# A change to a kernel

A Trainium2 kernel in raw Bass. Each change is traced through the code before it is run; then its result is given, and at the end why.

## The inputs

From the reference program:

~~~python
D_MODEL = 1024
BATCH = 1
SEQ = 512
DEPTH = 2
DEC_BATCH = 8
DEC_SEQ = 1
PAST_LEN = 4096
PAGE_SIZE = 128
N_AB = (DEPTH + 1) // 2
N_C = DEPTH // 2
EPS = 1e-6
D_A = D_MODEL // 2
CONV_W = 31
H_B = 4
D_BV = D_MODEL // 2
D_BK = D_BV // 2
DK_B = D_BK // H_B
DV_B = D_BV // H_B
GATE_RANK = 16
GATE_TAU = 16.0
GLA_CHUNK = 64
D_IN_AB = 2 * D_A + 2 * D_BK + 2 * D_BV + GATE_RANK
H_C = 16
D_NOPE = 64
D_ROPE = 32
D_V = 64
R_Q = 384
R_KV = 256
D_IN_C = R_Q + R_KV + D_ROPE
ROPE_BASE = 10000.0
MLA_SCALE = (D_NOPE + D_ROPE) ** -0.5
Q_BLOCK = 128
H_P = 8
N_KEYS = 128
N_EXPERTS = N_KEYS * N_KEYS
D_KEY = 256
D_HALF = D_KEY // 2
TOPK = 16
PEER_BLOCK = 128
kernel_name = 'hybrid_conv_gla_mla_peer_step'
~~~

The reference program's inputs, by name, type and shape:

~~~text
x_prompt: float32 [1, 512, 1024]
x_sample: float32 [8, 1, 1024]
cache_ckv: float32 [1, 320, 128, 256]
cache_kpe: float32 [1, 320, 128, 32]
state_conv: float32 [1, 8, 30, 512]
state_gla: float32 [1, 8, 4, 64, 128]
page_table: int32 [8, 32]
ab_norm: float32 [1, 1024]
ab_w_in: float32 [1, 1024, 2576]
conv_w: float32 [1, 31, 512]
conv_b: float32 [1, 512]
conv_ln_g: float32 [1, 512]
conv_ln_b: float32 [1, 512]
gla_w_gate: float32 [1, 16, 256]
gla_b_gate: float32 [1, 256]
gla_head_g: float32 [1, 128]
ab_w_out: float32 [1, 1024, 1024]
c_norm: float32 [1, 1024]
c_w_in: float32 [1, 1024, 672]
c_q_norm: float32 [1, 384]
c_kv_norm: float32 [1, 256]
c_w_q_b: float32 [1, 384, 1536]
c_w_uk: float32 [1, 256, 16, 64]
c_w_uv: float32 [1, 256, 16, 64]
c_w_out: float32 [1, 1024, 1024]
ffn_norm: float32 [2, 1024]
peer_w_q: float32 [2, 1024, 2048]
peer_keys: float32 [2, 8, 2, 128, 128]
peer_u: float32 [2, 16384, 1024]
peer_v: float32 [2, 16384, 1024]
final_norm: float32 [1024]
~~~

## The kernel

This version passes the check below. Parts that the changes do not touch are left out, as marked.

~~~python
from contextlib import ExitStack
import numpy as np
import concourse.bass as bass
from concourse import mybir
F32 = mybir.dt.float32
I32 = mybir.dt.int32
U32 = mybir.dt.uint32
ALU = mybir.AluOpType
ACT = mybir.ActivationFunctionType
AX = mybir.AxisListType
D_MODEL, SEQ, DEC_BATCH, PAST_LEN, PAGE = 1024, 512, 8, 4096, 128
EPS = 1e-6
# ... lines 13 to 15 left out
H_C, D_NOPE, D_ROPE, D_V, R_Q, R_KV = 16, 64, 32, 64, 384, 256
D_IN_C = R_Q + R_KV + D_ROPE
ROPE_BASE = 10000.0
MLA_SCALE = (D_NOPE + D_ROPE) ** -0.5
H_P, N_KEYS, D_KEY, D_HALF, TOPK = 8, 128, 256, 128, 16
N_EXPERTS = N_KEYS * N_KEYS
KC = D_MODEL // 128
TOK = SEQ + DEC_BATCH
NT = SEQ // 128
PAD = CONV_W - 1
NEG_MASK = -1.0e30
LEVELS = 7
NP = PAST_LEN // PAGE
# ... lines 29 to 32 left out
def bc(ap, shape):
    return ap.to_broadcast(shape)
# ... lines 35 to 39 left out
    def sem(name):
        made.append(nc.alloc_semaphore(prefix + name))
        return made[-1]
# ... lines 43 to 58 left out
        def sb(name, shape, dt=F32):
            return ctx.enter_context(nc.sbuf_tensor("a_" + name, shape, dt))
        sem = signals(nc, ctx, "a_")
# ... lines 62 to 87 left out
        ones = sb("ones", [128, 128])
        eps = sb("eps", [128, 1])
        masks = sb("masks", [128, LEVELS + 1, 128], I32)
        own_seq = sb("own_seq", [DEC_BATCH, DEC_BATCH])
# ... lines 92 to 123 left out
        half = TOK // 2
# ... lines 125 to 138 left out
        consts, r_gained = sem("consts"), sem("r_gained")
# ... lines 140 to 152 left out
        o_ps, osq_ready, hms_ready, hroot_ready, b_ready, bT_ps, bT_ready = (
            sem("o_ps"), sem("osq_ready"), sem("hms_ready"), sem("hroot_ready"), sem("b_ready"), sem("bT_ps"), sem("bT_ready"))
# ... lines 155 to 642 left out
        def sb(name, shape, dt=F32):
            return ctx.enter_context(nc.sbuf_tensor(f"p{layer}_{name}", shape, dt))
        def psum(name, shape):
            return ctx.enter_context(nc.psum_tensor(f"p{layer}_{name}", shape, F32))
        sem = signals(nc, ctx, f"p{layer}_")
        rows = sb("rows", [128, RING, 2 * D_MODEL])
        w_q = sb("w_q", [128, KC, H_P * D_KEY])
        keysT = sb("keysT", [128, 2 * H_P * N_KEYS])
# ... lines 651 to 653 left out
        iota16 = sb("iota16", [128, TOPK])
        spread = sb("spread", [DEC_BATCH, 128])
        gatherT = sb("gatherT", [128, DEC_BATCH])
        own_k = sb("own_k", [128, TOPK])
# ... lines 658 to 684 left out
        smp = sb("smp", [DEC_BATCH, 2, H_P * TOPK])
# ... lines 686 to 694 left out
        turn = psum("turn", [128, D_MODEL])
        q_bank = psum("q_bank", [128, 512])
        s_bank = psum("s_bank", [128, 512])
        loaded, w_q_first, w_q_in, zeroed = sem("loaded"), sem("w_q_first"), sem("w_q_in"), sem("zeroed")
        sq_ready, root_ready, xn_ready, xT_ps, xT_ready, xcur_ready = (sem("sq_ready"), sem("root_ready"), sem("xn_ready"), sem("xT_ps"), sem("xT_ready"), sem("xcur_ready"))
        q_ps, q_ready, s_ps, s_ready, routed, rel_ready, ex_ready = (sem("q_ps"), sem("q_ready"), sem("s_ps"), sem("s_ready"), sem("routed"), sem("rel_ready"), sem("ex_ready"))
        qT_ps, qT_ready, looked = sem("qT_ps"), sem("qT_ready"), sem("looked")
        rt, inv_ready, gates_ready, gate_copied = sem("rt"), sem("inv_ready"), sem("gates_ready"), sem("gate_copied")
# ... lines 703 to 775 left out
            def exps(m, n):
                act.wait_ge(rel_ready, m + 1)
                nc.scalar.activation(ex[0:n, :], rel[0:n, :], ACT.Exp, accum_out=ex_sum[0:n, :]).then_inc(ex_ready, 1)
# ... lines 779 to 1061 left out
            def scores(m, h, n, first=False):
                if not first:
                    pe.wait_ge(s_ready, m)
                pe.wait_ge(qT_ready, m + 1)
                for c in range(2):
                    last = nc.tensor.matmul(s_bank[0:n, 128 * c:128 * c + 128], qT[:, c, 0:n], keysT[:, bass.ds((2 * h + c) * N_KEYS, N_KEYS)], start=True, stop=True)
                last.then_inc(s_ps, 1)
# ... lines 1069 to 1155 left out
def latent_projections(nc, w, out, ident, x_sb, smp):
    with ExitStack() as ctx:
        def sb(name, shape, dt=F32):
            return ctx.enter_context(nc.sbuf_tensor("c_" + name, shape, dt))
        sem = signals(nc, ctx, "c_")
# ... lines 1161 to 1163 left out
        w_uv = sb("w_uv", [128, 2, H_C * D_V])
# ... lines 1165 to 1168 left out
        cos2 = sb("cos2", [128, NT + 1, D_ROPE])
        sin2 = sb("sin2", [128, NT + 1, D_ROPE])
        eps = sb("eps", [128, 1])
        causal = sb("causal", [128, 128])
# ... lines 1173 to 1178 left out
        ckv = sb("ckv", [128, 2, R_KV])
        ckvT = sb("ckvT", [128, 2, 128])
# ... lines 1181 to 1192 left out
        sums = sb("sums", [128, H_C])
        oT = rot[:, :, :, :].rearrange("p b h d -> p (b h d)").rearrange("p (k n) -> p k n", k=KC)
        ps = [ctx.enter_context(nc.psum_tensor(f"c_ps{i}", [128, 1024], F32)) for i in range(4)]
        small_in, w_in_in, wqb_in, wuk_in, wout_in = sem("small_in"), sem("w_in_in"), sem("wqb_in"), sem("wuk_in"), sem("wout_in")
        consts, sq_ready, root_ready, dve_step, xs_ready, xT_ps, xT_ready, z_ps = (sem("consts"), sem("sq_ready"), sem("root_ready"), sem("dve_step"), sem("xs_ready"), sem("xT_ps"), sem("xT_ready"), sem("z_ps"))
        zsq_ready, zroot_ready, lat_ready, latT_ps, cqT_ready, ckvT_ready = (sem("zsq_ready"), sem("zroot_ready"), sem("lat_ready"), sem("latT_ps"), sem("cqT_ready"), sem("ckvT_ready"))
        q_ps, q_ready, k_ps, k_used, v_ps, v_ready, rope_ready, qT_ps, qT_act, qT_dve = (sem("q_ps"), sem("q_ready"), sem("k_ps"), sem("k_used"), sem("v_ps"), sem("v_ready"), sem("rope_ready"), sem("qT_ps"), sem("qT_act"), sem("qT_dve"))
        s_ps, max_ready, neg_ready, p_ready, pT_ps, pT_ready, o_ps, o_ready, oT_ps, oT_ready, y_ps, y_used = (sem(n) for n in (
# ... lines 1201 to 1205 left out
        def _(sp):
# ... lines 1207 to 1214 left out
            for t in range(NT + 1):
# ... lines 1216 to 1221 left out
                sp.dma_start(ckv_dst, ckv[0:n, t % 2, :]).then_inc(stores, 16)
                sp.dma_start(kpe_dst, kz[0:n, t % 2, 64:96]).then_inc(stores, 16)
                sp.wait_ge(stores, 32 * (t + 1))
        @block.gpsimd
# ... lines 1226 to 1231 stand in the diff
                n = rows_of(t)
                if t:
                    act.wait_ge(xs_ready, t)
                if t >= 2:
                    act.wait_ge(oT_ps, t - 1)
# ... lines 1237 to 1243 stand in the diff
                act.wait_ge(z_ps, t + 1)
                junk = q[0:n, :, :].rearrange("p h d -> p (h d)")
                nc.scalar.activation(junk[:, 512:512 + R_Q], ps[0][0:n, 0:R_Q], ACT.Square, scale=R_Q ** -0.5, accum_out=rstd2[0:n, 0:1])
                nc.scalar.activation(junk[:, 1024:1024 + R_KV], ps[0][0:n, 512:512 + R_KV], ACT.Square, scale=R_KV ** -0.5, accum_out=rstd2[0:n, 1:2]).then_inc(zsq_ready, 1)
                act.wait_ge(zsq_ready, t + 1)
                nc.scalar.activation(rstd2[0:n, :], rstd2[0:n, :], ACT.Sqrt, bias=eps[0:n, :]).then_inc(zroot_ready, 1)
# ... lines 1250 to 1270 left out
                for h in range(H_C):
# ... lines 1272 to 1277 left out
                    nc.scalar.activation(prob[:, i % 2, 0:keys], ps[0][:, 512 * (i % 2):512 * (i % 2) + keys], ACT.Exp, scale=MLA_SCALE,
                                         bias=nmax[:, 1, i % 2:i % 2 + 1], accum_out=sums[:, h:h + 1]).then_inc(p_ready, 1)
# ... lines 1280 to 1282 left out
        def _(dve):
# ... lines 1284 to 1288 left out
            def rotate(dst, src, n, heads, t, tmp):
                c = bc(cos2[0:n, t, :].unsqueeze(1), [n, heads, D_ROPE])
                nc.vector.tensor_tensor(tmp[0:n, 1, 0:heads, 0:16], src[:, :, 16:32], bc(sin2[0:n, t, 0:16].unsqueeze(1), [n, heads, 16]), ALU.mult)
                nc.vector.tensor_tensor(tmp[0:n, 1, 0:heads, 16:32], src[:, :, 0:16], bc(sin2[0:n, t, 16:32].unsqueeze(1), [n, heads, 16]), ALU.mult)
# ... lines 1293 to 1299 stand in the diff
                step(nc.vector.reciprocal(rstd[0:n, :], rstd[0:n, :]))
                nc.vector.tensor_scalar(xs[0:n, :], x_sb[0:n, t, :], rstd[0:n, :], None, ALU.mult).then_inc(xs_ready, 1)
            def turn_in(t):
                n = rows_of(t)
                dve.wait_ge(xT_ps, t + 1)
                nc.vector.tensor_tensor(xT[:, :, 0:n], ps[3][:, :].rearrange("p (k n) -> p k n", k=KC)[:, :, 0:n], bc(norm_col[:].unsqueeze(2), [128, KC, n]), ALU.mult).then_inc(xT_ready, 1)
            scale_rows(0)
            turn_in(0)
            for t in range(NT + 1):
# ... lines 1309 to 1319 left out
                if t:
                    dve.wait_ge(y_ps, t)
                    nc.vector.tensor_tensor(x_sb[:, t - 1, :], x_sb[:, t - 1, :], ps[2][:, :], ALU.add).then_inc(y_used, 1)
                dve.wait_ge(latT_ps, t + 1)
                nc.vector.tensor_tensor(cqT[:, :, 0:n], ps[3][:, 0:384].rearrange("p (c n) -> p c n", c=3)[:, :, 0:n], bc(qn_col[:].unsqueeze(2), [128, 3, n]), ALU.mult).then_inc(cqT_ready, 1)
                if t < NT:
                    dve.wait_ge(k_ps, t + 1)
                    nc.vector.tensor_copy(kT[0:64, 0:8, cols_of(t)], ps[3][0:64, :].rearrange("p (h n) -> p h n", h=8)).then_inc(k_used, 1)
                    nc.vector.tensor_copy(kT[0:64, 8:16, cols_of(t)], ps[2][0:64, :].rearrange("p (h n) -> p h n", h=8)).then_inc(k_used, 1)
# ... lines 1329 to 1335 stand in the diff
                    nc.vector.tensor_copy(smp["qp"][:], bc(q[0:n, :, 64:96].unsqueeze(2), [n, H_C, 4, D_ROPE]))
# ... lines 1337 to 1341 left out
                def turn_out(i):
                    dve.wait_ge(pT_ps, i + 1)
                    if i >= 2:
                        dve.wait_ge(o_ps, i - 1)
                    nc.vector.tensor_copy(probT[:, i % 2, 0:keys], ps[1][:, 512 * (i % 2):512 * (i % 2) + keys]).then_inc(pT_ready, 1)
# ... lines 1347 to 1367 left out
        def _(pe):
# ... lines 1369 to 1374 left out
            def project(t, part):
                n = rows_of(t)
                at, lo, hi = ((0, 0, R_Q), (512, R_Q, D_IN_C))[part]
# ... lines 1378 to 1387 left out
            for t in range(NT + 1):
# ... lines 1389 to 1426 left out
                def scores(h):
                    i = H_C * t + h
                    if h >= 2:
                        pe.wait_ge(p_ready, i - 1)
                    dst = ps[0][:, 512 * (i % 2):512 * (i % 2) + keys]
                    nc.tensor.matmul(dst, qT[:, h, :], kT[:, h, 0:keys], start=True, stop=False)
                    nc.tensor.matmul(dst[:, 128 * t:128 * t + 128], ident[:], causal[:], start=False, stop=True).then_inc(s_ps, 1)
                def turn(h):
# ... lines 1435 to 1441 left out
                def weighted(h):
                    i = H_C * t + h
                    pe.wait_ge(pT_ready, i + 1)
                    for b in range(t + 1):
                        last = nc.tensor.matmul(ps[2][:, 64 * h:64 * h + 64], probT[:, i % 2, 128 * b:128 * b + 128], v[:, b, 64 * h:64 * h + 64], start=(b == 0), stop=(b == t))
                    last.then_inc(o_ps, 1)
# ... lines 1448 to 1464 left out
                pe.wait_ge(wout_in, 16)
# ... lines 1466 to 1469 left out
def latent_sample(nc, w, ident, x_sb, smp):
    B, NQ = DEC_BATCH, 4
    BUFS = 3
# ... lines 1473 to 1491 stand in the diff
            return past[:, b % BUFS, slot // KEYS_8, at:at + n]
# ... lines 1493 to 1547 stand in the diff
                    pool.wait_ge(o_ps, b - BUFS + 1)
                for g in range(PIECES):
                    nc.gpsimd.indirect_dma_start(out=past[:, b % BUFS, g, :], out_offset=None, in_=w["cache_rows"],
                                                 in_offset=bass.IndirectOffsetOnAxis(ap=row_ids[:, PIECES * b + g:PIECES * b + g + 1], axis=0)
                                                 ).then_inc(past_in[b % BUFS][g], 16)
        @block.scalar
        def _(act):
            nc.scalar.copy(kp_self[:], smp["kpeT"][64:96, :]).then_inc(kps_ready, 1)
# ... lines 1556 to 1580 stand in the diff
        def _(dve):
            dve.wait_ge(table_in, 48)
# ... lines 1583 to 1651 stand in the diff
        def _(pe):
            pe.wait_ge(table_ready, 1)
            nc.tensor.matmul(m_bank[:, 256:256 + NB], spread[:], table_f[:], start=True, stop=True).then_inc(ids_ps, 1)
# ... lines 1655 to 1658 left out
            last.then_inc(qnT_ps, 1)
            for h in range(H_C):
# ... lines 1661 to 1772 stand in the diff
            last.then_inc(y_ps, 1)
# ... lines 1774 to 1780 stand in the diff
        gain = ctx.enter_context(nc.sbuf_tensor("f_gain", [128, D_MODEL], F32))
        eps = ctx.enter_context(nc.sbuf_tensor("f_eps", [128, 1], F32))
        sq = ctx.enter_context(nc.sbuf_tensor("f_sq", [128, D_MODEL], F32))
        rstd = ctx.enter_context(nc.sbuf_tensor("f_rstd", [128, NT + 1], F32))
        sem = signals(nc, ctx, "f_")
        gain_in, eps_set, sq_ready, root_ready, inv_ready, y_ready, y_out = (sem(n) for n in (
# ... lines 1787 to 1792 left out
        def _(sp):
            sp.dma_start(gain[:], w["final_norm"].unsqueeze(0).to_broadcast([128, D_MODEL])).then_inc(gain_in, 16)
            for t in range(NT + 1):
                sp.wait_ge(y_ready, t + 1)
                dst = out["y_prompt"][0, 128 * t:128 * t + 128, :] if t < NT else out["y_sample"][:, 0, :]
# ... lines 1798 to 1819 left out
def constants():
    p = np.arange(128)
    masks = np.zeros((128, LEVELS + 1, 128), np.int32)
# ... lines 1823 to 1829 left out
    inv = np.power(np.float32(ROPE_BASE), -np.arange(D_ROPE // 2, dtype=np.float32) / np.float32(D_ROPE // 2)).astype(np.float32)
    ang = (pos[:, :, None] * inv).astype(np.float32)
    cos, sin = np.cos(ang).astype(np.float32), np.sin(ang).astype(np.float32)
# ... lines 1833 to 1839 stand in the diff
            "gatherT": (p[:, None] // TOPK == np.arange(DEC_BATCH)[None, :]).astype(np.float32),
# ... lines 1841 to 1860 left out
def program(nc, w, out):
    with ExitStack() as ctx:
        ident = ctx.enter_context(nc.sbuf_tensor("ident", [128, 128], F32))
        x_sb = ctx.enter_context(nc.sbuf_tensor("x_sb", [128, NT + 1, D_MODEL], F32))
        x_in = ctx.enter_context(nc.semaphore("x_in"))
        with nc.Block() as block:
            @block.sync
            def _(sp):
                sp.dma_start(ident[:], w["ident"]).then_inc(x_in, 16)
                for t in range(NT):
                    sp.dma_start(x_sb[:, t, :], w["x_prompt"][0, 128 * t:128 * t + 128, :]).then_inc(x_in, 16)
                sp.dma_start(x_sb[0:DEC_BATCH, NT, :], w["x_sample"][:, 0, :]).then_inc(x_in, 16)
# ... lines 1873 to 1875 left out
        with ExitStack() as odd:
            smp = sample_buffers(nc, odd)
            latent_projections(nc, w, out, ident, x_sb, smp)
# ... lines 1879 to 1885 stand in the diff
         "new_conv_prompt": (1, 1, PAD, D_A), "new_conv_sample": (1, DEC_BATCH, PAD, D_A),
# ... lines 1887 to 1892 left out
    arrays.update((k, a) for k, a in constants().items() if k in _USED)
    arrays.update((k, f()) for k, f in laid_out({n: np.asarray(a) for n, a in inputs.items()}).items() if k in _USED)
# ... lines 1895 to 1900 left out
~~~

## The check

Each version is built for the chip and then run in the instruction-level simulator with its race detector on. The run must end, and the outputs must be finite and agree with the reference within bounds. A version can fail by a data race, a semaphore race, a deadlock, NaN or inf, wrong values, a read of memory that it has not written, or a refusal by the build. The simulator fills memory that was never written with NaN and refuses most reads of bytes that still belong to an earlier tile.

## Change 1, to the kernel above

~~~diff
--- before.py
+++ after.py
@@ -1226,6 +1226,7 @@
         def _(pool):
             nc.gpsimd.memset(eps[:], EPS).then_inc(consts, 1)
             nc.gpsimd.memset(kz[:], 0.0).then_inc(consts, 1)
+            nc.gpsimd.memset(smp["ckv"][:], 0.0).then_inc(consts, 1)
         @block.scalar
         def _(act):
             def mean_square(t):
@@ -1237,7 +1238,7 @@
                 nc.scalar.activation(o[0:n, :], x_sb[0:n, t, :], ACT.Square, scale=D_MODEL ** -0.5, accum_out=rstd[0:n, :]).then_inc(sq_ready, 1)
                 act.wait_ge(sq_ready, t + 1)
                 nc.scalar.activation(rstd[0:n, :], rstd[0:n, :], ACT.Sqrt, bias=eps[0:n, :]).then_inc(root_ready, 1)
-            act.wait_ge(consts, 2)
+            act.wait_ge(consts, 3)
             mean_square(0)
             for t in range(NT + 1):
                 n = rows_of(t)
@@ -1293,7 +1294,7 @@
                 step(nc.vector.tensor_tensor(tmp[0:n, 0, 0:heads, :], src, c, ALU.mult))
                 return nc.vector.tensor_tensor(dst, tmp[0:n, 0, 0:heads, :], tmp[0:n, 1, 0:heads, :], ALU.add)
             dve.wait_ge(small_in, 16 * N_SMALL)
-            dve.wait_ge(consts, 2)
+            dve.wait_ge(consts, 3)
             def scale_rows(t):
                 n = rows_of(t)
                 dve.wait_ge(root_ready, t + 1)
@@ -1329,7 +1330,7 @@
                 dve.wait_ge(q_ready, 2 * (t + 1))
                 if t == NT:
                     dve.wait_ge(lat_ready, NT + 1)
-                    nc.vector.tensor_copy(smp["ckv"][:], ckv[0:n, t % 2, :])
+                    nc.vector.tensor_copy(smp["ckv"][0:n], ckv[0:n, t % 2, :])
                     rotate(q[0:n, :, 64:96], q[0:n, :, 64:96], n, H_C, t, rot).then_inc(rope_ready, 1)
                     dve.wait_ge(rope_ready, t + 1)
                     nc.vector.tensor_copy(smp["qn"][:], q[0:n, :, 0:64])
@@ -1473,19 +1474,27 @@
     KEYS_8 = 8
     PIECES = NP // KEYS_8
     NB = B * PIECES
+    G = NP // NQ
+    M = 2 * H_C
+    KEYS = NQ * 128
+    TURNS = G + 2
+    CKV_BUFS = 6
     with ExitStack() as ctx:
         def sb(name, shape, dt=F32):
             return ctx.enter_context(nc.sbuf_tensor("d_" + name, shape, dt))
         sem = signals(nc, ctx, "d_")
-        w_ukT = sb("w_ukT", [128, H_C // 2, R_KV])
-        w_uv = sb("w_uv", [128, 2, H_C * D_V])
+        w_up = sb("w_up", [128, 2 * H_C * D_V])
+        w_ukT = w_up[:, :].rearrange("p (h r) -> p h r", h=H_C // 2)
+        w_uv = w_up[:, :].rearrange("p (c n) -> p c n", c=2)
         table = sb("table", [KEYS_8, NB], I32)
         table_f = sb("table_f", [KEYS_8, NB])
         spread = sb("spread", [KEYS_8, 128])
         part = sb("part", [128, 1])
         row_ids = sb("row_ids", [128, NB], I32)
         four = sb("four", [128, NQ])
-        ones = sb("ones", [128, 128])
+        fold = sb("fold", [128, 128])
+        fold_h = sb("fold_h", [128, H_C])
+        one = sb("one", [1, 1])
         past = sb("past", [128, BUFS, PIECES, KEYS_8 * (R_KV + D_ROPE)])
         def latent(b, slot, c=None):
             at, n = (R_KV * (slot % KEYS_8), R_KV) if c is None else (R_KV * (slot % KEYS_8) + 128 * c, 128)
@@ -1493,55 +1502,77 @@
         W_OUT_IN = (B - 3) % BUFS
         w_out = past[:, W_OUT_IN].rearrange("p s r -> p (s r)")[:, 0:KC * D_MODEL].rearrange("p (k n) -> p k n", k=KC)
         qnT = sb("qnT", [128, H_C // 2, B])
-        qlT = sb("qlT", [128, 2, B, H_C])
-        qpT = sb("qpT", [128, B, NQ, H_C])
-        qp_self = sb("qp_self", [32, B, H_C])
+        qlT = sb("qlT", [128, 2, B, M])
+        qpT = sb("qpT", [128, B, NQ, M])
+        qp_self = sb("qp_self", [32, B, M])
         kp_self = sb("kp_self", [32, B])
-        self_s = sb("self_s", [1, B * H_C])
-        self_row = sb("self_row", [1, B, R_KV])
-        ckvT = sb("ckvT", [128, 2, NQ * 2 * 128])
-        kpeT = sb("kpeT", [128, NP // NQ, 128])
-        sc = sb("sc", [128, 2, NP + 1, H_C])
-        m1 = sb("m1", [128, H_C])
-        mx = sb("mx", [H_C, 1])
-        dmx = sb("dmx", [H_C, H_C])
-        sums = sb("sums", [128, H_C])
-        inv = sb("inv", [H_C, 1])
-        o_n = sb("o_n", [H_C, R_KV])
+        self_s = sb("self_s", [128, B, B])
+        ckvT = sb("ckvT", [128, CKV_BUFS, 2, KEYS])
+        kpeT = sb("kpeT", [128, G, 128])
+        sc = sb("sc", [128, 2 * KEYS])
+        self_e = sb("self_e", [128, 128])
+        pT = sb("pT", [128, G, 128])
+        self_pT = sb("self_pT", [128, M])
+        m1 = sb("m1", [128, 2])
+        mx = sb("mx", [1, M])
+        nmx = sb("nmx", [1, 4, M])
+        nbias = sb("nbias", [128, 1])
+        sums = sb("sums", [128, 2])
+        total = sb("total", [128, 1])
+        inv = sb("inv", [128, 1])
+        o_n = sb("o_n", [128, R_KV])
         olT = sb("olT", [128, 2, H_C, B])
         oT = sb("oT", [128, KC, B])
         turn = [ctx.enter_context(nc.psum_tensor(f"d_turn{i}", [128, 1024], F32)) for i in range(2)]
-        s_bank = ctx.enter_context(nc.psum_tensor("d_s", [128, 512], F32))
+        s_bank = ctx.enter_context(nc.psum_tensor("d_s", [128, 2 * KEYS], F32))
         m_bank = ctx.enter_context(nc.psum_tensor("d_m", [128, 512], F32))
-        o_bank = [ctx.enter_context(nc.psum_tensor(f"d_o{i}", [128, 512], F32)) for i in range(2)]
-        loaded, wout_in, table_in, consts = sem("loaded"), sem("wout_in"), sem("table_in"), sem("consts")
+        o_bank = ctx.enter_context(nc.psum_tensor("d_o", [128, 2 * R_KV], F32))
+        m1_row, bias_col, total_cols = m_bank[0:1, 0:128], m_bank[:, 128:129], m_bank[:, 132:134]
+        fold_out, self_turned = m_bank[:, 192:192 + 2 * H_C], m_bank[:, 256:384]
+        def group(j):
+            return slice(M * j, M * j + M)
+        def buf(g):
+            return ckvT[:, g % CKV_BUFS]
+        loaded, uv_in, wout_in, table_in, consts = sem("loaded"), sem("uv_in"), sem("wout_in"), sem("table_in"), sem("consts")
         table_ready, ids_ps, ids_ready = sem("table_ready"), sem("ids_ps"), sem("ids_ready")
         past_in = [[sem(f"past_in{b}_{g}") for g in range(PIECES)] for b in range(BUFS)]
-        qnT_ps, qnT_ready, ql_ps, ql_ready, qp_ps, qp_ready, self_ps, self_ready, row_in, kps_ready = (sem(n) for n in (
-            "qnT_ps", "qnT_ready", "ql_ps", "ql_ready", "qp_ps", "qp_ready", "self_ps", "self_ready", "row_in", "kps_ready"))
-        kpeT_ps, kpeT_ready, turn_ps, turn_act, turn_dve, turn_used, sc_ready = (sem(n) for n in (
-            "kpeT_ps", "kpeT_ready", "turn_ps", "turn_act", "turn_dve", "turn_used", "sc_ready"))
-        self_put, m1_ready, m1T_ps, mx_ready, dmx_ready, mb_ps, rel_ready, p_ready, sum_ready, sumb_ps, inv_ready, o_ps, o_used, masked, olT_ps, olT_ready = (sem(n) for n in (
-            "self_put", "m1_ready", "m1T_ps", "mx_ready", "dmx_ready", "mb_ps", "rel_ready", "p_ready", "sum_ready", "sumb_ps", "inv_ready", "o_ps", "o_used", "masked", "olT_ps", "olT_ready"))
+        qnT_ps, qnT_ready, ql_ps, ql_ready, qp_ps, qp_ready, self_ps, self_ready, kps_ready = (sem(n) for n in (
+            "qnT_ps", "qnT_ready", "ql_ps", "ql_ready", "qp_ps", "qp_ready", "self_ps", "self_ready", "kps_ready"))
+        turn_ps, turn_act, turn_dve, s_ps = sem("turn_ps"), sem("turn_act"), sem("turn_dve"), sem("s_ps")
+        max_ready, m1_ready, m1T_ps, mx_ready, nmx_ready, bias_ps, bias_ready, e_ready, self_e_ready = (sem(n) for n in (
+            "max_ready", "m1_ready", "m1T_ps", "mx_ready", "nmx_ready", "bias_ps", "bias_ready", "e_ready", "self_e_ready"))
+        self_turn_ps, self_pT_ready, total_ps, total_ready, inv_ready, o_ps, o_used, fold_ps, olT_ready = (sem(n) for n in (
+            "self_turn_ps", "self_pT_ready", "total_ps", "total_ready", "inv_ready", "o_ps", "o_used", "fold_ps", "olT_ready"))
         oT_ps, oT_ready, y_ps, y_used = sem("oT_ps"), sem("oT_ready"), sem("y_ps"), sem("y_used")
         block = ctx.enter_context(nc.Block())
-        G = NP // NQ
-        RELATIVE_AT = 3
+        KPE, PT = 0, 7
+        GROUP_TURN = (1, 2, 3, 4, 5, 6, 8, 9)
+        def turn_count(i, b):
+            return TURNS * b + i + (b == 0 and i < PT)
+        def turned(i, b):
+            return (turn_act, TURNS // 2 * b + i // 2 + (b == 0 and i < PT)) if i % 2 else (turn_dve, TURNS // 2 * b + i // 2 + 1)
+        def weights_use(b):
+            return (PT, b + 1) if b + 1 < B else (0, B)
+        def weights_turned(b):
+            return turned(PT, b + 1) if b + 1 < B else (turn_act, TURNS // 2 * B)
         @block.sync
         def _(sp):
             sp.dma_start(table[:], w["page_cols"]).then_inc(table_in, 16)
             sp.dma_start(spread[:], w["spread"]).then_inc(table_in, 16)
             sp.dma_start(part[:], w["sixteenth"]).then_inc(table_in, 16)
-            sp.dma_start(w_ukT[:], w["w_ukT"]).then_inc(loaded, 16)
+            sp.dma_start(w_ukT, w["w_ukT"]).then_inc(loaded, 16)
             sp.dma_start(four[:], w["four"]).then_inc(loaded, 16)
-            sp.dma_start(self_row[:].rearrange("a b r -> a (b r)"), smp["ckv"][:]).then_inc(row_in, 16)
-            sp.dma_start(w_uv[:], w["c_w_uv"][0].rearrange("(k p) h n -> p k (h n)", p=128)).then_inc(wout_in, 16)
+            sp.dma_start(fold[:], w["fold"]).then_inc(loaded, 16)
+            sp.dma_start(fold_h[:], w["fold_h"]).then_inc(loaded, 16)
+            sp.wait_ge(ql_ps, 1)
+            sp.dma_start(w_uv, w["c_w_uv"][0].rearrange("(k p) h n -> p k (h n)", p=128)).then_inc(uv_in, 16)
             sp.wait_ge(o_ps, B - 2)
             sp.dma_start(w_out, w["c_w_out"][0].rearrange("(k p) n -> p k n", p=128)).then_inc(wout_in, 16)
         @block.gpsimd
         def _(pool):
-            nc.gpsimd.memset(ones[:], 1.0).then_inc(consts, 1)
-            nc.gpsimd.memset(sc[:, :, NP, :], NEG_MASK).then_inc(consts, 1)
+            nc.gpsimd.memset(one[:], 1.0).then_inc(consts, 1)
+            nc.gpsimd.memset(self_s[:], NEG_MASK).then_inc(consts, 1)
+            nc.gpsimd.memset(self_e[:], 0.0).then_inc(consts, 1)
             pool.wait_ge(ids_ready, 1)
             for b in range(B):
                 if b >= BUFS:
@@ -1556,25 +1587,40 @@
             act.wait_ge(qnT_ps, 1)
             nc.scalar.copy(qnT[:].rearrange("p h b -> p (h b)"), m_bank[:, 0:64]).then_inc(qnT_ready, 1)
             act.wait_ge(ql_ps, 1)
-            for odd in range(2):
-                nc.scalar.copy(qlT[:].rearrange("p c b (a o) -> p o c a b", o=2)[:, odd], turn[0][:, 512 * odd:512 * odd + 128].rearrange("p (c a b) -> p c a b", c=2, a=8)).then_inc(ql_ready, 1)
-            act.wait_ge(self_ps, 1)
-            nc.scalar.copy(self_s[:], m_bank[0:1, 0:B * H_C]).then_inc(self_ready, 1)
+            for twin in range(2):
+                for odd in range(2):
+                    nc.scalar.copy(qlT[:, :, :, H_C * twin:H_C * twin + H_C].rearrange("p c b (a o) -> p o c a b", o=2)[:, odd],
+                                   turn[0][:, 512 * odd:512 * odd + 128].rearrange("p (c a b) -> p c a b", c=2, a=8)).then_inc(ql_ready, 1)
+            act.wait_ge(consts, 3)
+            def page_out(b, g):
+                act.wait_ge(turn_ps, turn_count(GROUP_TURN[g], b))
+                nc.scalar.copy(buf(g).rearrange("p c n -> p (c n)"), turn[1][:, :]).then_inc(turn_act, 1)
             def exps(b):
-                act.wait_ge(rel_ready, b + 1)
-                nc.scalar.activation(sc[:, b % 2], sc[:, b % 2], ACT.Exp, scale=MLA_SCALE).then_inc(p_ready, 1)
+                act.wait_ge(bias_ps, b + 1)
+                nc.scalar.copy(nbias[:], bias_col).then_inc(bias_ready, 1)
+                act.wait_ge(bias_ready, b + 1)
+                if b:
+                    act.wait_ge(total_ps, b)
+                    act.wait_ge(self_turn_ps, b)
+                    act.wait_ge(turn_ps, turn_count(*weights_use(b - 1)))
+                nc.scalar.activation(sc[:], s_bank[:, :], ACT.Exp, bias=nbias[:], scale=MLA_SCALE, accum_out=sums[:, 0:1]).then_inc(e_ready, 1)
+                nc.scalar.activation(self_e[:, 0:B], self_s[:, b, :], ACT.Exp, bias=nbias[:], scale=MLA_SCALE, accum_out=sums[:, 1:2]).then_inc(self_e_ready, 1)
+            def weights_out(b):
+                act.wait_ge(turn_ps, turn_count(*weights_use(b)))
+                nc.scalar.copy(pT[:].rearrange("p g n -> p (g n)"), turn[1][:, :]).then_inc(turn_act, 1)
+                act.wait_ge(self_turn_ps, b + 1)
+                nc.scalar.copy(self_pT[:], self_turned[:, 0:M]).then_inc(self_pT_ready, 1)
             for b in range(B):
-                act.wait_ge(kpeT_ps, b + 1)
-                nc.scalar.copy(kpeT[:].rearrange("p g n -> p (g n)"), turn[0][:, :]).then_inc(kpeT_ready, 1)
-                for g in range(1, G, 2):
-                    i = b * G + g
-                    act.wait_ge(turn_ps, i + 1)
-                    if i >= 2:
-                        act.wait_ge(turn_used, i - 1)
-                    nc.scalar.copy(ckvT[:, i % 2, :], turn[1 - i % 2][:, :]).then_inc(turn_act, 1)
-                    if b and g == RELATIVE_AT:
-                        exps(b - 1)
+                page_out(b, 0)
+                page_out(b, 2)
+                if b:
+                    exps(b - 1)
+                page_out(b, 4)
+                if b:
+                    weights_out(b - 1)
+                page_out(b, 7)
             exps(B - 1)
+            weights_out(B - 1)
             act.wait_ge(oT_ps, 1)
             nc.scalar.copy(oT[:].rearrange("p k b -> p (k b)"), m_bank[:, 0:64]).then_inc(oT_ready, 1)
         @block.vector
@@ -1583,69 +1629,67 @@
             nc.vector.tensor_copy(table_f[:], table[:]).then_inc(table_ready, 1)
             dve.wait_ge(ids_ps, 1)
             nc.vector.tensor_scalar(row_ids[:], m_bank[:, 256:256 + NB], 128.0 / KEYS_8, part[:], ALU.mult, ALU.add).then_inc(ids_ready, 1)
-            dve.wait_ge(loaded, 32)
+            dve.wait_ge(loaded, 64)
             dve.wait_ge(qp_ps, 1)
             src = turn[1][:, 0:128].rearrange("p (h b) -> p b h", b=B)
-            nc.vector.tensor_copy(qp_self[:], src[0:32]).then_inc(qp_ready, 1)
-            nc.vector.tensor_tensor(qpT[:], bc(src.unsqueeze(2), [128, B, NQ, H_C]), bc(four[:].unsqueeze(1).unsqueeze(3), [128, B, NQ, H_C]), ALU.mult).then_inc(qp_ready, 1)
+            for twin in range(2):
+                at = slice(H_C * twin, H_C * twin + H_C)
+                nc.vector.tensor_copy(qp_self[:, :, at], src[0:32]).then_inc(qp_ready, 1)
+                nc.vector.tensor_tensor(qpT[:, :, :, at], bc(src.unsqueeze(2), [128, B, NQ, H_C]), bc(four[:].unsqueeze(1).unsqueeze(3), [128, B, NQ, H_C]), ALU.mult).then_inc(qp_ready, 1)
+            dve.wait_ge(consts, 3)
+            dve.wait_ge(self_ps, 1)
+            nc.vector.tensor_copy(self_s[0:M].rearrange("p a b -> p (a b)")[:, 0:B * B:B + 1], m_bank[0:M, 0:B]).then_inc(self_ready, 1)
             dve.wait_ge(self_ready, 1)
-            dve.wait_ge(consts, 2)
+            def rope_out(b):
+                dve.wait_ge(turn_ps, turn_count(KPE, b))
+                nc.vector.tensor_copy(kpeT[:].rearrange("p g n -> p (g n)"), turn[0][:, :]).then_inc(turn_dve, 1)
+            def page_out(b, g):
+                dve.wait_ge(turn_ps, turn_count(GROUP_TURN[g], b))
+                nc.vector.tensor_copy(buf(g).rearrange("p c n -> p (c n)"), turn[0][:, :]).then_inc(turn_dve, 1)
+            def partial_max(b):
+                dve.wait_ge(s_ps, 2 * (b + 1))
+                nc.vector.tensor_reduce(m1[:, 0:1], s_bank[:, :], AX.X, ALU.max).then_inc(max_ready, 1)
+                dve.wait_ge(max_ready, b + 1)
+                if b:
+                    dve.wait_ge(m1T_ps, b)
+                nc.vector.tensor_tensor(m1[:, 1:2], m1[:, 0:1], self_s[:, b, b:b + 1], ALU.max).then_inc(m1_ready, 1)
             def largest(b):
                 dve.wait_ge(m1T_ps, b + 1)
-                nc.vector.tensor_reduce(mx[:], m_bank[0:H_C, 0:128], AX.X, ALU.max).then_inc(mx_ready, 1)
+                nc.vector.tensor_reduce(mx[:], m1_row.rearrange("p (j h) -> p h j", j=4), AX.X, ALU.max).then_inc(mx_ready, 1)
                 dve.wait_ge(mx_ready, b + 1)
-                nc.vector.tensor_scalar(dmx[:], ident[0:H_C, 0:H_C], mx[:], None, ALU.mult).then_inc(dmx_ready, 1)
-            def relative(b):
-                dve.wait_ge(mb_ps, b + 1)
-                nc.vector.tensor_tensor(sc[:, b % 2], sc[:, b % 2], bc(m_bank[:, 256:256 + H_C].unsqueeze(1), [128, NP + 1, H_C]), ALU.subtract).then_inc(rel_ready, 1)
-            def partial_sums(b):
-                dve.wait_ge(p_ready, b + 1)
-                nc.vector.tensor_reduce(sums[:], sc[:, b % 2].rearrange("p g h -> p h g"), AX.X, ALU.add).then_inc(sum_ready, 1)
+                if b:
+                    dve.wait_ge(bias_ps, b)
+                nc.vector.tensor_scalar(nmx[:], bc(mx[:].unsqueeze(1), [1, 4, M]), -MLA_SCALE, None, ALU.mult).then_inc(nmx_ready, 1)
             def normed(b):
-                dve.wait_ge(sumb_ps, b + 1)
-                nc.vector.reciprocal(inv[:], m_bank[0:H_C, 288:289]).then_inc(inv_ready, 1)
+                dve.wait_ge(total_ps, b + 1)
+                nc.vector.tensor_reduce(total[:], total_cols, AX.X, ALU.add).then_inc(total_ready, 1)
+                dve.wait_ge(total_ready, b + 1)
+                nc.vector.reciprocal(inv[:], total[:]).then_inc(inv_ready, 1)
                 dve.wait_ge(inv_ready, b + 1)
                 dve.wait_ge(o_ps, b + 1)
-                nc.vector.tensor_scalar(o_n[:], o_bank[b % 2][0:H_C, 0:R_KV], inv[:], None, ALU.mult).then_inc(o_used, 1)
-            def turned_out(b):
-                dve.wait_ge(olT_ps, b + 1)
-                nc.vector.tensor_copy(olT[:, :, :, b], o_bank[b % 2][:, R_KV:R_KV + 2 * H_C].rearrange("p (c h) -> p c h", c=2)).then_inc(olT_ready, 1)
+                if b:
+                    dve.wait_ge(fold_ps, b)
+                nc.vector.tensor_scalar(o_n[:], o_bank[:, R_KV * (b % 2):R_KV * (b % 2) + R_KV], inv[:], None, ALU.mult).then_inc(o_used, 1)
+            def folded(b):
+                dve.wait_ge(fold_ps, b + 1)
+                nc.vector.tensor_copy(olT[:, :, :, b], fold_out.rearrange("p (c h) -> p c h", c=2)).then_inc(olT_ready, 1)
             for b in range(B):
-                for g in range(0, G, 2):
-                    i = b * G + g
-                    dve.wait_ge(turn_ps, i + 1)
-                    if i >= 2:
-                        dve.wait_ge(turn_used, i - 1)
-                    nc.vector.tensor_copy(ckvT[:, i % 2, :], turn[1 - i % 2][:, :]).then_inc(turn_dve, 1)
-                    if b and g == 0:
-                        largest(b - 1)
-                    if b and g == 2:
-                        relative(b - 1)
-                    if b >= 2 and g == 4:
-                        normed(b - 2)
-                    if b and g == 4:
-                        partial_sums(b - 1)
-                    if b >= 2 and g == 6:
-                        turned_out(b - 2)
-                dve.wait_ge(turn_used, G * (b + 1))
-                own = sc[:, b % 2]
+                rope_out(b)
+                page_out(b, 1)
+                if b:
+                    largest(b - 1)
                 if b >= 2:
-                    dve.wait_ge(o_ps, b - 1)
-                nc.vector.tensor_copy(own[:, 0:NP, :].rearrange("p g h -> p (g h)"), s_bank[:, :]).then_inc(sc_ready, 1)
-                if b >= 2:
-                    nc.vector.memset(own[:, NP, :], NEG_MASK).then_inc(masked, 1)
-                    dve.wait_ge(masked, b - 1)
-                nc.vector.tensor_copy(own[0:1, NP, :], self_s[:, H_C * b:H_C * b + H_C]).then_inc(self_put, 1)
-                dve.wait_ge(self_put, b + 1)
-                dve.wait_ge(sc_ready, b + 1)
-                nc.vector.tensor_reduce(m1[:], own.rearrange("p g h -> p h g"), AX.X, ALU.max).then_inc(m1_ready, 1)
+                    folded(b - 2)
+                page_out(b, 3)
+                page_out(b, 5)
+                page_out(b, 6)
+                if b:
+                    normed(b - 1)
+                partial_max(b)
             largest(B - 1)
-            relative(B - 1)
-            normed(B - 2)
-            partial_sums(B - 1)
-            turned_out(B - 2)
+            folded(B - 2)
             normed(B - 1)
-            turned_out(B - 1)
+            folded(B - 1)
             dve.wait_ge(y_ps, 1)
             nc.vector.tensor_tensor(x_sb[0:B, NT, :], x_sb[0:B, NT, :], turn[0][0:B, :], ALU.add).then_inc(y_used, 1)
         @block.tensor
@@ -1661,112 +1705,140 @@
                 last = nc.tensor.transpose(turn[1][:, 8 * h:8 * h + 8], smp["qp"][:, h].rearrange("p a d -> p (a d)"), ident[0:B, 0:B])
             last.then_inc(qp_ps, 1)
             pe.wait_ge(qnT_ready, 1)
-            pe.wait_ge(loaded, 32)
+            pe.wait_ge(loaded, 64)
             for h in range(H_C):
                 rows = slice(64 * (h % 2), 64 * (h % 2) + 64)
                 for c in range(2):
                     at = 512 * (h % 2) + 64 * c + 8 * (h // 2)
                     last = nc.tensor.matmul(turn[0][:, at:at + 8], w_ukT[rows, h // 2, 128 * c:128 * c + 128], qnT[rows, h // 2, :], start=True, stop=True)
             last.then_inc(ql_ps, 1)
-            pe.wait_ge(ql_ready, 2)
-            pe.wait_ge(qp_ready, 2)
+            pe.wait_ge(ql_ready, 4)
+            pe.wait_ge(qp_ready, 4)
             pe.wait_ge(kps_ready, 1)
             for b in range(B):
-                dst = m_bank[0:1, H_C * b:H_C * b + H_C]
+                dst = m_bank[0:M, b:b + 1]
                 for c in range(2):
-                    nc.tensor.matmul(dst, smp["ckvT"][:, c, b:b + 1], qlT[:, c, b, :], start=(c == 0), stop=False)
-                last = nc.tensor.matmul(dst, kp_self[:, b:b + 1], qp_self[:, b, :], start=False, stop=True)
+                    nc.tensor.matmul(dst, qlT[:, c, b, :], smp["ckvT"][:, c, b:b + 1], start=(c == 0), stop=False)
+                last = nc.tensor.matmul(dst, qp_self[:, b, :], kp_self[:, b:b + 1], start=False, stop=True)
             last.then_inc(self_ps, 1)
             pe.wait_ge(self_ready, 1)
-            pe.wait_ge(row_in, 16)
-            pe.wait_ge(consts, 1)
-            def spread_max(b):
-                pe.wait_ge(dmx_ready, b + 1)
-                nc.tensor.matmul(m_bank[:, 256:256 + H_C], ones[0:H_C, :], dmx[:], start=True, stop=True).then_inc(mb_ps, 1)
-            def turn_max(b):
-                pe.wait_ge(m1_ready, b + 1)
-                nc.tensor.transpose(m_bank[0:H_C, 0:128], m1[:], ident[:]).then_inc(m1T_ps, 1)
-            def weighted(b, first, end):
-                if first == 0:
-                    pe.wait_ge(p_ready, b + 1)
-                    if b >= 2:
-                        pe.wait_ge(olT_ready, b - 1)
-                for p in range(first, end):
-                    nc.tensor.matmul(o_bank[b % 2][0:H_C, 0:R_KV], sc[:, b % 2, p, :], latent(b, p), start=(p == 0), stop=False)
-                if end < NP:
-                    return
-                nc.tensor.matmul(o_bank[b % 2][0:H_C, 0:R_KV], sc[0:1, b % 2, NP, :], self_row[:, b, :], start=False, stop=True).then_inc(o_ps, 1)
-                pe.wait_ge(sum_ready, b + 1)
-                pe.wait_ge(rel_ready, min(b + 2, B))
-                nc.tensor.matmul(m_bank[0:H_C, 288:289], sums[:], ones[:, 0:1], start=True, stop=True).then_inc(sumb_ps, 1)
-            def turn_out(b):
-                pe.wait_ge(o_used, b + 1)
-                for c in range(2):
-                    last = nc.tensor.transpose(o_bank[b % 2][:, R_KV + H_C * c:R_KV + H_C * c + H_C], o_n[:, 128 * c:128 * c + 128], ident[0:H_C, 0:H_C])
-                last.then_inc(olT_ps, 1)
-            for b in range(B):
-                def turn_pages(g):
-                    i = b * G + g
-                    if g >= 1 or b:
-                        j = i - 2
-                        if g == 1:
-                            pe.wait_ge(kpeT_ready, b + 1)
-                        if j >= 0:
-                            pe.wait_ge(turn_act if j % 2 else turn_dve, j // 2 + 1)
-                    for p in range(NQ):
-                        for c in range(2):
-                            last = nc.tensor.transpose(turn[1 - i % 2][:, 256 * p + 128 * c:256 * p + 128 * c + 128], latent(b, NQ * g + p, c), ident[:])
-                    last.then_inc(turn_ps, 1)
-                def group_scores(g):
-                    i = b * G + g
-                    pe.wait_ge(turn_act if i % 2 else turn_dve, i // 2 + 1)
-                    at = NQ * H_C * g
-                    nc.tensor.matmul(s_bank[:, at:at + NQ * H_C], kpeT[:, g, :], qpT[:, b].rearrange("p a h -> p (a h)"), start=True, stop=False)
-                    for p in range(NQ):
-                        for c in range(2):
-                            last = nc.tensor.matmul(s_bank[:, at + H_C * p:at + H_C * p + H_C], ckvT[:, i % 2, 256 * p + 128 * c:256 * p + 128 * c + 128], qlT[:, c, b, :],
-                                                    start=False, stop=(c == 1 and p == NQ - 1))
-                    last.then_inc(turn_used, 1)
-                if b:
-                    pe.wait_ge(turn_act, b * G // 2)
+            pe.wait_ge(consts, 3)
+            def turn_free(i, b):
+                before = i - 4 if b == 0 and i == PT + 2 else i - 2
+                if before >= 0:
+                    pe.wait_ge(*turned(before, b))
+                elif b:
+                    pe.wait_ge(*turned(before + TURNS, b - 1))
+            def turn_rope(b):
+                turn_free(KPE, b)
                 for g in range(G):
                     if g % 2 == 0:
                         pe.wait_ge(past_in[b % BUFS][g // 2], 16 * (b // BUFS + 1))
-                    last = nc.tensor.transpose(turn[0][:, 128 * g:128 * g + 128], past[:, b % BUFS, g // 2, KEYS_8 * R_KV + 128 * (g % 2):KEYS_8 * R_KV + 128 * (g % 2) + 128], ident[:])
-                last.then_inc(kpeT_ps, 1)
-                turn_pages(0)
+                    at = KEYS_8 * R_KV + 128 * (g % 2)
+                    last = nc.tensor.transpose(turn[0][:, 128 * g:128 * g + 128], past[:, b % BUFS, g // 2, at:at + 128], ident[:])
+                last.then_inc(turn_ps, 1)
+            def turn_pages(b, g):
+                i = GROUP_TURN[g]
+                turn_free(i, b)
+                for c in range(2):
+                    for a in range(NQ):
+                        last = nc.tensor.transpose(turn[i % 2][:, KEYS * c + 128 * a:KEYS * c + 128 * a + 128], latent(b, NQ * g + a, c), ident[:])
+                last.then_inc(turn_ps, 1)
+            def scores(b, half):
+                for g in range(4 * half, 4 * half + 4):
+                    pe.wait_ge(*turned(GROUP_TURN[g], b))
+                pe.wait_ge(*turned(KPE, b))
+                if b:
+                    pe.wait_ge(e_ready, b)
+                for c in range(2):
+                    for j in range(4):
+                        nc.tensor.matmul(s_bank[group(j), KEYS * half:KEYS * half + KEYS], qlT[:, c, b, :], buf(4 * half + j)[:, c, :], start=(c == 0), stop=False)
+                for a in range(NQ):
+                    for j in range(4):
+                        at = KEYS * half + 128 * a
+                        last = nc.tensor.matmul(s_bank[group(j), at:at + 128], qpT[:, b, a, :], kpeT[:, 4 * half + j, :], start=False, stop=(a == NQ - 1))
+                last.then_inc(s_ps, 1)
+            def turn_max(b):
+                pe.wait_ge(m1_ready, b + 1)
+                nc.tensor.transpose(m1_row, m1[:, 1:2], ident[:]).then_inc(m1T_ps, 1)
+            def spread_max(b):
+                pe.wait_ge(nmx_ready, b + 1)
+                if b:
+                    pe.wait_ge(bias_ready, b)
+                nc.tensor.matmul(bias_col, nmx[:].rearrange("p j h -> p (j h)"), one[:], start=True, stop=True).then_inc(bias_ps, 1)
+            def turn_weights(b):
+                turn_free(*((PT, b + 1) if b + 1 < B else (1, B)))
+                pe.wait_ge(e_ready, b + 1)
+                for q in range(G):
+                    last = nc.tensor.transpose(turn[1][:, 128 * q:128 * q + 128], sc[:, 128 * q:128 * q + 128], ident[:])
+                last.then_inc(turn_ps, 1)
+                pe.wait_ge(self_e_ready, b + 1)
+                if b:
+                    pe.wait_ge(self_pT_ready, b)
+                nc.tensor.transpose(self_turned, self_e[:], ident[:]).then_inc(self_turn_ps, 1)
+            def total_sums(b):
+                if b:
+                    pe.wait_ge(total_ready, b)
+                nc.tensor.matmul(total_cols, fold[:], sums[:], start=True, stop=True).then_inc(total_ps, 1)
+            def weighted(b):
+                pe.wait_ge(*weights_turned(b))
+                pe.wait_ge(self_pT_ready, b + 1)
+                if b >= 2:
+                    pe.wait_ge(o_used, b - 1)
+                at = slice(R_KV * (b % 2), R_KV * (b % 2) + R_KV)
+                for q in range(G):
+                    for j in range(4):
+                        slot = NQ * (4 * (q // 4) + j) + q % 4
+                        nc.tensor.matmul(o_bank[group(j), at], pT[:, q, group(j)], latent(b, slot), start=(q == 0), stop=(q == G - 1 and j > 0))
+                nc.tensor.matmul(o_bank[group(0), at], self_pT[:], smp_rows(b), start=False, stop=True).then_inc(o_ps, 1)
+            def smp_rows(b):
+                return smp["ckv"][:]
+            def fold_heads(b):
+                pe.wait_ge(o_used, b + 1)
+                if b:
+                    pe.wait_ge(olT_ready, b)
+                for c in range(2):
+                    last = nc.tensor.matmul(fold_out[:, H_C * c:H_C * c + H_C], o_n[:, 128 * c:128 * c + 128], fold_h[:], start=True, stop=True)
+                last.then_inc(fold_ps, 1)
+            for b in range(B):
+                turn_rope(b)
+                turn_pages(b, 0)
+                if b >= 2:
+                    fold_heads(b - 2)
+                turn_pages(b, 1)
                 if b:
                     turn_max(b - 1)
-                pe.wait_ge(kpeT_ready, b + 1)
+                turn_pages(b, 2)
+                turn_pages(b, 3)
                 if b:
-                    pe.wait_ge(sc_ready, b)
-                for g in range(G):
-                    if g + 1 < G:
-                        turn_pages(g + 1)
-                    group_scores(g)
-                    if b and g == 1:
-                        spread_max(b - 1)
-                    if b >= 2 and g < 4:
-                        weighted(b - 2, 16 + 4 * g, 20 + 4 * g)
-                    if b and g >= 4:
-                        weighted(b - 1, 4 * g - 16, 4 * g - 12)
-                    if b >= 2 and g == 5:
-                        turn_out(b - 2)
+                    spread_max(b - 1)
+                turn_pages(b, 4)
+                turn_pages(b, 5)
+                scores(b, 0)
+                if b:
+                    turn_weights(b - 1)
+                turn_pages(b, 6)
+                turn_pages(b, 7)
+                if b:
+                    total_sums(b - 1)
+                    weighted(b - 1)
+                scores(b, 1)
             turn_max(B - 1)
-            weighted(B - 2, 16, 28)
+            fold_heads(B - 2)
             spread_max(B - 1)
-            weighted(B - 2, 28, NP)
-            weighted(B - 1, 0, NP)
-            turn_out(B - 2)
-            turn_out(B - 1)
+            turn_weights(B - 1)
+            total_sums(B - 1)
+            weighted(B - 1)
+            fold_heads(B - 1)
             pe.wait_ge(olT_ready, B)
-            pe.wait_ge(wout_in, 32)
+            pe.wait_ge(uv_in, 16)
             for h in range(H_C):
                 rows = slice(64 * (h % 2), 64 * (h % 2) + 64)
                 for c in range(2):
                     last = nc.tensor.matmul(m_bank[rows, 8 * (h // 2):8 * (h // 2) + 8], w_uv[:, c, 64 * h:64 * h + 64], olT[:, c, h, :], start=(c == 0), stop=(c == 1))
             last.then_inc(oT_ps, 1)
             pe.wait_ge(oT_ready, 1)
+            pe.wait_ge(wout_in, 16)
             for n in range(2):
                 for k in range(KC):
                     last = nc.tensor.matmul(turn[0][0:B, 512 * n:512 * n + 512], oT[:, k, :], w_out[:, k, 512 * n:512 * n + 512], start=(k == 0), stop=(k == KC - 1))
@@ -1774,7 +1846,7 @@
 def sample_buffers(nc, ctx):
     def sb(name, shape):
         return ctx.enter_context(nc.sbuf_tensor("smp_" + name, shape, F32))
-    return {"ckv": sb("ckv", [DEC_BATCH, R_KV]), "ckvT": sb("ckvT", [128, 2, DEC_BATCH]), "kpeT": sb("kpeT", [96, DEC_BATCH]),
+    return {"ckv": sb("ckv", [128, R_KV]), "ckvT": sb("ckvT", [128, 2, DEC_BATCH]), "kpeT": sb("kpeT", [96, DEC_BATCH]),
             "qn": sb("qn", [DEC_BATCH, H_C, D_NOPE]), "qp": sb("qp", [DEC_BATCH, H_C, 4, D_ROPE])}
 def final_norm(nc, w, out, x_sb):
     with ExitStack() as ctx:
@@ -1833,7 +1905,9 @@
     return {"cos2": np.concatenate([cos, cos], axis=2), "sin2": np.concatenate([-sin, sin], axis=2),
             "causal": np.where(p[None, :] <= p[:, None], 0.0, NEG_MASK).astype(np.float32),
             "four": (p[:, None] // D_ROPE == np.arange(4)[None, :]).astype(np.float32),
-            "ident": np.eye(128, dtype=np.float32), "level_masks": masks,
+            "ident": np.eye(128, dtype=np.float32),
+            "fold": (p[:, None] % 32 == p[None, :] % 32).astype(np.float32),
+            "fold_h": (p[:, None] % 32 == np.arange(H_C)[None, :]).astype(np.float32), "level_masks": masks,
             "own_seq": np.eye(DEC_BATCH, dtype=np.float32),
             "iota16": np.tile(np.arange(TOPK, dtype=np.float32), (128, 1)),
             "spread": (p[None, :] // TOPK == np.arange(DEC_BATCH)[:, None]).astype(np.float32),
@@ -1879,7 +1953,7 @@
             latent_sample(nc, w, ident, x_sb, smp)
         peer_layer(nc, w, 1, ident, x_sb)
         final_norm(nc, w, out, x_sb)
-_USED = ['ab_norm_cols', 'ab_w_in', 'ab_w_out', 'c_kv_norm', 'c_norm_cols', 'c_w_in', 'c_w_out', 'c_w_q_b', 'c_w_uk', 'c_w_uv', 'cache_rows', 'causal', 'chan_cols', 'conv_w_cols', 'cos2', 'ffn_norm', 'final_norm', 'four', 'gate_b_cols', 'gatherT', 'gla_head_g', 'gla_w_gate', 'ident', 'iota16', 'keysT', 'level_masks', 'own_k', 'own_seq', 'page_cols', 'peer_uv0', 'peer_uv1', 'peer_w_q', 'q_norm_cols', 'sin2', 'sixteenth', 'spread', 'state_conv', 'state_conv_cols', 'state_gla', 'w_ukT', 'x_prompt', 'x_sample']
+_USED = ['ab_norm_cols', 'ab_w_in', 'ab_w_out', 'c_kv_norm', 'c_norm_cols', 'c_w_in', 'c_w_out', 'c_w_q_b', 'c_w_uk', 'c_w_uv', 'cache_rows', 'causal', 'chan_cols', 'conv_w_cols', 'cos2', 'ffn_norm', 'final_norm', 'fold', 'fold_h', 'four', 'gate_b_cols', 'gatherT', 'gla_head_g', 'gla_w_gate', 'ident', 'iota16', 'keysT', 'level_masks', 'own_k', 'own_seq', 'page_cols', 'peer_uv0', 'peer_uv1', 'peer_w_q', 'q_norm_cols', 'sin2', 'sixteenth', 'spread', 'state_conv', 'state_conv_cols', 'state_gla', 'w_ukT', 'x_prompt', 'x_sample']
 _OUTS = {"y_prompt": (1, SEQ, D_MODEL), "y_sample": (DEC_BATCH, 1, D_MODEL),
          "new_ckv_prompt": (1, 1, SEQ, R_KV), "new_kpe_prompt": (1, 1, SEQ, D_ROPE),
          "new_ckv_sample": (1, DEC_BATCH, 1, R_KV), "new_kpe_sample": (1, DEC_BATCH, 1, D_ROPE),
~~~

### Trace

1. Hunks in order.
- `latent_projections`: a third Pool memset on `smp["ckv"]`, `consts` waits raised from 2 to 3, and the sample copy limited to `[0:n]`.
- `latent_sample` buffers: `w_up` overlays `w_ukT` and `w_uv`; six `ckvT` buffers; new `sc`, `self_e`, `pT`, `self_pT`. PSUM: two `turn` tiles, `s_bank` (1024 columns), `m_bank`, `o_bank` (one tile for both parities).
- Queues: ACT, DVE and PE bodies are rewritten around `turn_ps`, `turn_act`, `turn_dve`.
- `sample_buffers`: `ckv` becomes [128, R_KV]. Constants `fold` and `fold_h` are added and listed in `_USED`.

2. Does the zero fill of `smp["ckv"]` race with the copy? DVE runs `dve.wait_ge(consts, 3)` before any work, and three memsets give exactly 3. Rows 8 to 127 are zero before `weighted` reads all 128.

3. Space. PSUM: 2+2 banks of `turn`, 2 of `s_bank`, 1 of `m_bank`, 1 of `o_bank`, which is 8. SBUF per partition: `past` 110592, `w_up` 8192, `ckvT` 24576, `kpeT`, `sc` and `pT` 12288, query tiles 7168, small ones about 5.5 KB, then `x_sb`, `ident` and `smp` about 34 KB. That is near 203,000 of about 212,992. It fits with about 10 KB over.

4. Overlay. `sp.wait_ge(ql_ps, 1)` precedes the `w_uv` load, and `ql_ps` is on the last matmul that reads `w_ukT`. PE completes matmuls in order, so the overwrite is safe. `loaded` counts `w_ukT`, `four`, `fold`, `fold_h`: 64, as waited for.

5. Turn counts. PE with b=0 makes turns i=0..6, 8, 9: nine. `turn_count(0,0)`=1, (6,0)=7, (8,0)=8, (9,0)=9; (0,1)=10, (7,1)=17, (9,1)=19. The PE order at b=1 (rope, pages 0 to 5, weights, pages 6 and 7) gives the same. ACT at b=0 makes 1, 2, 3, 4 for i=1, 3, 5, 9, and at b=1 makes 5..9; `turned` gives 3 for (5,0), 4 for (9,0), 8 for (7,1). The last: `turn_weights(7)` is turn 80, and ACT reaches 40. All agree.

6. Deadlock? At b=1 PE reaches `scores(1,0)`, which needs `e_ready` 1. ACT's `exps(0)` needs `bias_ps` 1, issued by `spread_max(0)` before `turn_pages(1,4)`. `turn_free(7,1)` needs page 4's copy, which follows `exps(0)` on ACT. `turn_pages(1,7)` needs `weights_out(0)`, whose sources are already issued. No cycle. The `past` reload for b=3 waits for `o_ps` 1, produced in iteration 1.

7. Buffer reuse. Group 6 goes to `ckvT` buffer 0, group 7 to buffer 1. Their turns are issued after `scores(b,0)`, so the copies follow the reads. Group 0 of b+1 follows `scores(b,1)` likewise. `sc`, `sums` and `self_e` are guarded in `exps` by `turn_ps`, `total_ps` and `self_turn_ps`.

8. Values. `scores` uses row group j for page group 4*half+j and column block a; `slot = NQ * (4 * (q // 4) + j) + q % 4` matches. The heads are doubled to M=32; `fold` sums rows equal modulo 32 and `fold_h` takes one of each pair, so nothing is counted twice. The self entry sits in group 0 only; its other rows hold NEG_MASK and exponentiate to 0. Each quadrant's `start` at q=0 or c=0 opens one group in that bank.

9. `o_bank` is now one bank for both parities. Can `weighted(b)` write while `normed(b-1)` reads the other half? Its own wait is only `o_used` b-1. However `fold_heads(b-1)`, earlier on PE in the same iteration, runs `pe.wait_ge(o_used, b + 1)` with its argument b-1, that is `o_used` b. The read has ended.

10. `m_bank` holds `m1_row`, `bias_col`, `total_cols`, `fold_out` and `self_turned` in one 2 KiB bank over all quadrants. The Trainium skill states under PSUM that two engines on one bank and quadrant at once collide even at disjoint columns. Each PE write therefore needs an order against every ACT or DVE read there.

11. Take b=2. DVE runs `largest(1)`, whose last instruction increments `nmx_ready` to 2, and only then `folded(0)`, which reads `fold_out` (columns 192 to 223). PE runs `fold_heads(0)`, `turn_max(1)`, pages 2 and 3, then `spread_max(1)`, which writes column 128. Its waits are `nmx_ready` 2 and `bias_ready` 1. Does anything make it wait for `folded(0)`? That read increments `olT_ready`, and PE's next wait on that is `fold_heads(1)` in iteration 3. Page 3's wait is for DVE's copy of page 1, before `largest`. So the bias matmul writes `m_bank` with no order against DVE's read of it. ACT's copy of `bias_col` is unordered with that read too.

12. Does another pair share the gap? `total_sums(1)` writes columns 132 and 133. PE passed `turned(7,2)`, which is the `pT` copy; ACT's following `nc.scalar.copy(self_pT[:], self_turned[:, 0:M])` reads `m_bank` and signals `self_pT_ready`, whose count for this copy PE first awaits in `weighted`, after `total_sums`. This first arises at b=1 with `total_sums(0)`. At the end `total_sums(B-1)` follows `turn_weights(B-1)` with no wait on ACT's copy.

13. The removed code did order such pairs: `pe.wait_ge(rel_ready, min(b + 2, B))` stood before a matmul on columns 288 while DVE read columns 256 to 271, disjoint bytes in this bank. No new line replaces that protection for `self_turned` or `fold_out`.

14. Forecast. Values, counts and space close. What remains is unordered same-bank access in `m_bank`: first `total_sums(0)` against ACT's copy of `self_turned`, then `spread_max(1)` against `folded(0)`. The byte ranges are disjoint, so the verdict depends on the check working by bank, which its wording on PSUM bank conflicts suggests. A data race is expected.

Verdict before the run: it fails with a data race (chance of passing: 31 in 100).

### Result

The version failed with a data race.

~~~text
PsumBankConflict: PSUM bank conflict (core 0): PE WRITE(d_m) and the earlier Activation READ(d_m) both use PSUM bank 6, partitions 0-31, and nothing orders them: the earlier instruction is Activation instruction #643 and engine PE is only synchronized with Activation instructions through #642.
Prior Instruction I-6847 : ACT TensorCopy wait:S[d_self_turn_ps]>=1 out=[dt.float32@d_self_pT_set:[[32, 128], [1, 32]]] in=[dt.float32@d_m_set+256:[[512, 128], [1, 32]]]  update:S[d_self_pT_ready]++1
Current Instruction I-7603 :  PE Matmult out=[dt.float32@d_m_set+132:[[512, 128], [1, 2]]] in=[dt.float32@d_sums_set:[[2, 128], [1, 2]], dt.float32@d_fold_set:[[128, 128], [1, 128]]] start_tensor_calc=True stop_tensor_calc=True tile_size=(128, 128) tile_position=(0, 0)  update:S[d_total_ps]++1
~~~

## Trying a fix

Step 12 found this fault: PE's write at `d_m`+132 is `total_sums`, and ACT's read at +256 (instruction #643) is the `self_pT` copy. Step 11's `folded` gap is mended too, as is the tail, where `fold_heads(B - 2)` may overlap `largest(B - 1)` reading `m1_row`.

~~~diff
--- before.py
+++ after.py
@@ -1766,4 +1766,5 @@
                 if b:
                     pe.wait_ge(bias_ready, b)
+                    pe.wait_ge(olT_ready, b)
                 nc.tensor.matmul(bias_col, nmx[:].rearrange("p j h -> p (j h)"), one[:], start=True, stop=True).then_inc(bias_ps, 1)
             def turn_weights(b):
@@ -1778,4 +1779,5 @@
                 nc.tensor.transpose(self_turned, self_e[:], ident[:]).then_inc(self_turn_ps, 1)
             def total_sums(b):
+                pe.wait_ge(self_pT_ready, b + 1)
                 if b:
                     pe.wait_ge(total_ready, b)
@@ -1824,6 +1826,6 @@
                     weighted(b - 1)
                 scores(b, 1)
+            fold_heads(B - 2)
             turn_max(B - 1)
-            fold_heads(B - 2)
             spread_max(B - 1)
             turn_weights(B - 1)
~~~

All five `m_bank` writes per sample now follow the earlier reads: `folded` before `spread_max`, ACT's `self_pT` copy before `total_sums`, and in the tail `fold_heads` before `turn_max`. Both added waits name reads whose sources PE has already issued, so no cycle appears. No space or count changes. The remaining risk is a fault that the first stop hid: wrong values, or a conflict at a later sample or in left-out lines. A pass is likely. Chance of passing: 84 in 100.

The patched version passed the check.

The run confirms the patched program passes; it was not run on a chip. The patch cures the fault: PE now waits for ACT's `self_pT` copy itself. It gives up the overlap of `total_sums` with that copy, and of `spread_max` with `folded`. The wait on `self_pT_ready` in `weighted` is now redundant. The `spread_max` wait and the tail swap rest on the code: no run tested either alone.

## Why change 1 failed

The rule that decides the case is the Trainium skill's on its PSUM page: two engines on one bank and quadrant need ordering, disjoint columns included.

Before the change no ACT copy of `self_turned` existed. The matmul for the sums had its own wait, on `rel_ready`, against the other engine's read in this bank.

By that page, an overlap on the chip raises `PSUM_COLLISION` and can corrupt the read. Nothing in the failing version prevents the overlap, but how often timing produces it was not run.

The trace in hindsight. Step 12 decided it, with the exact pair and trip that the message reports.

Step 10's "over all quadrants" is false for `m1_row`: `m_bank[0:1, 0:128]` is one partition, quadrant 0. The other four regions do span all quadrants.

Step 14's "which its wording on PSUM bank conflicts suggests" has no support: the check as printed names data races but says nothing of PSUM banks. The result settles step 14's doubt: for these two engines' accesses in PSUM the check works by bank and partitions, not by bytes.

Step 11's gap, `spread_max(1)` against `folded(0)`, was never reported by a run. In the patched version `spread_max` waits for `olT_ready`, which also puts ACT's copy of `bias_col` after `folded`.

The trace missed the tail pair, likewise never reported. The patched version puts `fold_heads(B - 2)` before `turn_max(B - 1)`, so `largest(B - 1)` starts after both writes.

To carry over. When a change packs several small results into one PSUM bank, list every engine's access to that bank and find, for each pair on different engines that shares a quadrant, the wait or chain of waits that puts the later access after the end of the earlier one. It may name the earlier access's own semaphore or that of a later instruction ordered after it. A wait for the instruction just before the earlier access does not cover it.
